# A change to a kernel

A Trainium2 kernel in Tile. Each change is traced through the code before it is run; then its result is given, and at the end why.

## The inputs

From the reference program:

~~~python
D_MODEL = 1024
BATCH = 1
SEQ = 256
DEPTH = 1
D_RNN = 1024
RNN_BLOCKS = 16
RNN_BW = D_RNN // RNN_BLOCKS
CONV_W = 4
LRU_C = 8.0
N_HEADS = 16
N_KV = 4
HEAD_DIM = 64
GROUP = N_HEADS // N_KV
WINDOW = 128
BLOCK_Q = 128
Q_DIM = N_HEADS * HEAD_DIM
KV_DIM = N_KV * HEAD_DIM
N_EXPERTS = 32
TOP_K = 4
D_FF = 1024
SWIGLU_LIMIT = 7.0
SWIGLU_ALPHA = 1.702
MOE_BLOCK = 128
EPS = 1e-6
SPLITS = (D_RNN, D_RNN, Q_DIM, KV_DIM, KV_DIM, D_MODEL, D_MODEL)
D_IN = sum(SPLITS)
DEPTH_2 = 2
GRID_W = 64
CTX_LEN = 256
CONV_CH = 512
CONV_WIDTH = 31
N_HEADS_2 = 8
V_DIM = 2 * HEAD_DIM
QK_W = N_HEADS_2 * 2 * HEAD_DIM
ATTN_W = N_HEADS_2 * V_DIM
Q_BLOCK = 128
ROPE_BASE = 10000.0
POOL_CH = 512
POOL_WINDOWS = (2, 4, 8, 16)
POOL_GROUP = POOL_CH // len(POOL_WINDOWS)
N_BRANCH = 3
D_FF_2 = -(-(8 * D_MODEL) // (3 * 256)) * 256
N_MOD = 6
COL_A = 0
COL_Q = COL_A + 2 * CONV_CH
COL_K = COL_Q + QK_W
COL_V = COL_K + QK_W
COL_P = COL_V + ATTN_W
COL_G = COL_P + POOL_CH
def setup_inputs(seed=0):
    out = dict(first_inputs(seed))
    for name, value in second_inputs(seed + 1).items():
        if name != "x":
            out[name + "_2"] = value
    return out
def setup_inputs(seed=0):
    import zlib
    import numpy as np
    out = dict(_drawn_inputs(seed))
    spreads = {}
    factors = {'norm_post_ffn': 3.899,
     'rg_b_a': 8.0,
     'rg_b_x': 8.0,
     'attn_sinks': 4.13,
     'router_b': 3.161,
     'moe_b1': 7.95,
     'moe_b2': 8.0,
     'g_pre_mix_2': 6.784,
     'g_post_mix_2': 7.201,
     'b_gate_2': 8.0,
     'conv_b_2': 8.0,
     'conv_ln_g_2': 8.0,
     'conv_ln_b_2': 8.0,
     'lam_q1_2': 8.0,
     'lam_k1_2': 8.0,
     'lam_q2_2': 4.056,
     'lam_k2_2': 4.667,
     'subln_g_2': 8.0,
     'g_pre_ffn_2': 5.383,
     'g_post_ffn_2': 7.511}
    for name, (base, spread) in spreads.items():
        noise = np.random.default_rng([zlib.crc32(name.encode()), seed]).standard_normal(out[name].shape)
        drawn = base * np.exp(spread * noise) if base else spread * noise
        out[name] = __import__('jax').numpy.asarray(drawn.astype(out[name].dtype))
    for name, factor in factors.items():
        out[name] = (out[name] * factor).astype(out[name].dtype)
    return out
~~~

## The kernel

This version passes the check below. Parts that the changes do not touch are left out, as marked.

~~~python
import math
from contextlib import ExitStack
import numpy as np
import concourse.bass as bass
import concourse.tile as tile
from concourse import mybir
F32 = mybir.dt.float32
F32R = mybir.dt.float32r
BF16 = mybir.dt.bfloat16
I32 = mybir.dt.int32
U32 = mybir.dt.uint32
AF = mybir.ActivationFunctionType
OP = mybir.AluOpType
AX = mybir.AxisListType
# ... lines 15 to 29 stand in the diff
    c = 2048 // kt
    return w.reshape(kt, 128, n // c, c // 128, 128).transpose(2, 1, 3, 0, 4).reshape(n // c, 128, 2048)
def _tm(w):
    k, n = w.shape
# ... lines 34 to 37 left out
def _consts():
    ident = np.eye(128, dtype=np.float32)
    t = np.arange(128)
    lower = (t[:, None] < t[None, :]).astype(np.float32)
    iota = np.broadcast_to(np.arange(128, dtype=np.float32), (128, 128))
    dist = (t[:, None] + 128 - np.arange(256)[None, :]).astype(np.float32)
    dist = np.where((dist >= 0) & (dist < 128), dist, np.float32(NEG)).astype(np.float32)
    dist = np.concatenate([dist, dist[:, 128:]], axis=1)
    rot = np.zeros((128, 128), np.float32)
    for m in range(128):
        if m % 32 < 16:
            rot[m + 16, m] = -1.0
        else:
            rot[m - 16, m] = 1.0
    inv = np.float32(10000.0) ** (-np.arange(0, 32, 2, dtype=np.float32) / np.float32(32))
    tok = np.arange(256)
    ang = np.zeros((64, 256), np.float32)
    for r in range(64):
        base = (tok // 64 if r < 32 else tok % 64).astype(np.float32)
        ang[r] = base * inv[r % 16]
    ang = np.concatenate([ang, ang], axis=0)
    cinv = []
    for w in WINS:
        lo = np.clip(tok - w // 2, 0, 256)
# ... lines 62 to 68 stand in the diff
        off[k] = (o, o + v.shape[1])
        o += v.shape[1]
    return np.ascontiguousarray(np.concatenate(list(parts.values()), axis=1).astype(np.float32)), off
_CST, _COFF = _consts()
def _layout(inputs):
    f = {k: np.asarray(v) for k, v in inputs.items()}
    cols, cw = {}, []
    n = 0
    def add(name, v):
        nonlocal n
        v = v.reshape(-1, 128).T
        cols[name] = (n, n + v.shape[1])
# ... lines 81 to 126 left out
        return np.repeat(b.reshape(3, 4, 1, 512), 32, axis=2).reshape(3, 128, 512)
# ... lines 128 to 144 left out
    w1 = f["moe_w1"][0].reshape(NE, 4, 2, 128, 2, 512, 2).transpose(0, 4, 1, 3, 2, 6, 5)
# ... lines 146 to 152 left out
    out["w_y2"] = np.stack([np.concatenate([_fm(f["w_attn_out_2"][l]), _fm(f["w_conv_out_2"][l]), _fm(f["w_pool_out_2"][l])])
                            for l in range(2)])
    out["wpg"] = f["w_pool_group_2"].transpose(0, 2, 1, 3).reshape(2, 128, 512)
    out["w_out2"] = np.stack([_tm(f["w_out_2"][l]) for l in range(2)])
    w = f["w_ffn_in_2"]
    out["w_f1"] = np.stack([_fm(w[l]) for l in range(2)])
    w = f["w_ffn_out_2"]
    out["w_f2a"] = np.stack([np.concatenate([_tm(w[l][0:1024]), _tm(w[l][1024:2048])]) for l in range(2)])
    out["w_f2b"] = np.stack([_tm(w[l][2048:2816]) for l in range(2)])
    return {k: np.ascontiguousarray(v) for k, v in out.items()}, cols, rows
def drain(gen):
    for _ in gen:
# ... lines 165 to 172 stand in the diff
                acc = 0.0
                break
class _Path:
# ... lines 176 to 187 stand in the diff
    def __init__(self, tc, ctx, A, cols, rows, dbg=None):
        self.tc, self.nc, self.A = tc, tc.nc, A
        self.V, self.S, self.G, self.T = tc.nc.vector, tc.nc.scalar, tc.nc.gpsimd, tc.nc.tensor
        self.coff, self.roff = cols, rows
        self.dbg = dbg
        self.px = _Path(self, ["a"], ["b"], "left")
        self.pc = _Path(self, ["c"], ["c"], "right")
        self.cp = ctx.enter_context(self.px.pool("const"))
        self.rawp = ctx.enter_context(self.px.pool("raw", RAW))
        self.hlp = ctx.enter_context(self.px.pool("hl", 4))
        self.dp = ctx.enter_context(tc.tile_pool(name="dram", bufs=1, space=bass.MemoryType.DRAM))
        self.pp = ctx.enter_context(tc.tile_pool(name="ps", bufs=1, space=PSUM))
        nc = self.nc
        ncol = A["cols"].shape[1]
        self.cols = self.cp.tile([128, ncol], F32, name="cols")
        nc.sync.dma_start(self.cols, A["cols"])
        self.pw = self.cp.tile([128, 1], F32, name="pw")
        self.V.memset(self.pw, -0.5)
        self.eps = self.cp.tile([128, 1], F32, name="eps")
# ... lines 207 to 212 stand in the diff
        t = pool.tile([128, b - a], F32, name="c_" + n)
        (eng or self.nc.sync).dma_start(t, self.A["cst"][:, a:b])
        return t
    def col(self, n, i=None):
        a, b = self.coff[n]
        return self.cols[:, a:b] if i is None else self.cols[:, a + i:a + i + 1]
    def row(self, pool, n):
        a, b = self.roff[n]
        t = pool.tile([128, b - a], F32, name="r_" + n)
        self.nc.sync.dma_start(t, self.A["rows"][:, a:b].to_broadcast([128, b - a]))
        return t
    def bank(self, tag):
# ... lines 225 to 231 stand in the diff
        return t
    def split(self, src, n=1024):
        h = self.hlp.tile([128, 1024], F32R, name="wh", tag="wh")
        l = self.hlp.tile([128, 1024], F32R, name="wl", tag="wl")
        self.S.activation(h[:, :n], src, AF.Copy)
        self.nsplit += 1
        e = self.G if self.pool_every and self.nsplit % self.pool_every == 0 else self.V
        e.tensor_sub(l[:, :n], src, h[:, :n].bitcast(F32))
        return h, l
    def fm(self, p, src, act, kt, use):
        raw = self.raw(src)
        nf = 8 // kt
        ps = None
        for half in range(2):
            wh, wl = self.split(raw[:, half * 1024:(half + 1) * 1024])
            for ft in range(nf):
# ... lines 248 to 251 left out
                for k in range(kt):
                    w = slice((ft * kt + k) * 128, (ft * kt + k) * 128 + 128)
                    ah, al = act(k)
                    self.T.matmul(o, wh[:, w], ah, start=(k == 0), stop=False)
                    self.T.matmul(o, wh[:, w], al, start=False, stop=False)
# ... lines 257 to 262 stand in the diff
        for k0 in range(0, kt, 4):
            n = min(4, kt - k0)
            hv.append(self.split(raw[:, k0 * 256:(k0 + n) * 256], n * 256))
        ps = p.psd().rearrange("p (a n) -> p a n", a=2)
        for t in range(2):
            for k in range(kt):
                wh, wl = hv[k // 4]
                w = slice((k % 4) * 256, (k % 4) * 256 + 256)
                ah, al = act(k)
                ah, al = ah[:, t * 128:(t + 1) * 128], al[:, t * 128:(t + 1) * 128]
                self.T.matmul(ps[:, t], ah, wh[:, w], start=(k == 0), stop=False)
# ... lines 274 to 279 stand in the diff
        self.S.activation(t, c, AF.Tanh, scale=0.5)
        self.V.scalar_tensor_tensor(s, t, 1.0, c, op0=OP.add, op1=OP.mult)
        self.V.tensor_scalar(s, s, 0.5, None, op0=OP.mult)
        return s
    def mod_group(self, st, wsrc, bsrc, g, modg, colT, parts, tag="c"):
        ps = self.bank(tag)
        for k in range(8):
            raw = self.raw(wsrc[k * 128:(k + 1) * 128, g * 2048:(g + 1) * 2048])
            for j in range(4):
                self.T.matmul(ps[32 * j:32 * j + 32, :], st[:, k, :], raw[:, 512 * j:512 * (j + 1)],
                              start=(k == 0), stop=(k == 7), tile_position=(0, 32 * j))
            if k < 7:
                yield 1
# ... lines 293 to 295 left out
        if g:
            h = slice(64 * g - 64, 64 * g)
            self.V.tensor_copy(modg[h], dst[h])
        pt = self.pst().rearrange("p (b j r) -> p b j r", b=4, j=4)
        for i in range(4):
            self.T.transpose(pt[:, i].rearrange("p j r -> p (j r)"), dst[:, i * 128:(i + 1) * 128], self.ident)
        for ct, r in zip(colT, parts):
# ... lines 303 to 316 left out
        self.G.tensor_tensor(r, r, self.pw.to_broadcast([128, n]), op=OP.pow)
# ... lines 318 to 324 left out
    def transposed(self, pool, x, r, use):
# ... lines 326 to 328 left out
        for k in range(0, 8, 2):
            pt = self.pst().rearrange("p (k t) -> p k t", k=2)
# ... lines 331 to 345 left out
    def res_chunk(self, pool, st, y, G, ps, c, acc=None):
        sl = slice(c * 256, (c + 1) * 256)
        jk = pool.tile([128, 256], BF16, name="rjk", tag="rjk", bufs=2)
        src = ps
        if acc is not None:
            self.V.tensor_add(acc[:, :, sl], acc[:, :, sl], ps)
            src = acc[:, :, sl]
# ... lines 353 to 357 left out
        self.V.reduce_sum(ss, st, axis=AX.X)
# ... lines 359 to 362 left out
        if self.dbg is not None and name in self.dbg:
            self.nc.sync.dma_start(self.dbg[name], ap)
    def block1(self, x):
        nc, tc, A, V, S, G, T = self.nc, self.tc, self.A, self.V, self.S, self.G, self.T
# ... lines 367 to 373 left out
            hl = sp.tile([128, 8, 256], F32R, name="hl")
# ... lines 375 to 540 left out
    def heads1(self, at, f, qf, kz, vt, yah, yal):
        V, S, T, G = self.V, self.S, self.T, self.G
# ... lines 543 to 555 left out
        V.tensor_tensor(m, m, sk, op=OP.max)
# ... lines 557 to 568 left out
        py = self.pst()
        for hb in range(2):
            pt = self.pst()
# ... lines 572 to 584 left out
    def moe(self, x):
        nc, tc, A, V, S, G, T = self.nc, self.tc, self.A, self.V, self.S, self.G, self.T
        modT = self.modT
        p = self.px
        with ExitStack() as es:
            sp = es.enter_context(p.pool("moe"))
            A2 = sp.tile([128, 8], F32, name="A2")
            B2 = modT[:, 24:32]
            V.scalar_tensor_tensor(A2, modT[:, 32:40], 1.0, self.col("npf"), op0=OP.add, op1=OP.mult)
            b1 = sp.tile([128, 512], F32, name="b1")
            nc.sync.dma_start(b1, A["b1"])
            xn = sp.tile([128, 2, 1024], F32, name="xn2")
            acc = sp.tile([128, 2, 1024], F32, name="acc")
            posm = sp.tile([128, 2, NE], F32, name="posm")
# ... lines 599 to 604 stand in the diff
                def use(k, ps):
                    for kk in range(2):
                        i = k + kk
                        S.activation(hT[:, i, :], ps[:, kk], AF.Identity, bias=B2[:, i:i + 1], scale=A2[:, i:i + 1])
                self.transposed(rp, x, r, use)
                for a in range(2):
                    V.tensor_scalar(xn[:, a], x[:, a], r[:, a:a + 1], None, op0=OP.mult)
                b2 = rp.tile([128, 1024], F32, name="b2")
                G.memset(b2, 0.0)
                nc.sync.dma_start(b2[0:NE, :], A["b2"])
# ... lines 615 to 620 stand in the diff
                one = rp.tile([128, 1], F32, name="ones")
                V.memset(one, 1.0)
                ones = one.to_broadcast([128, 128])
                for a in range(2):
                    ps = p.pss()
                    for k in range(8):
                        T.matmul(ps[:, 0:NE], hT[:, k, a * 128:(a + 1) * 128], rw[:, k, :], start=(k == 0), stop=(k == 7))
                    V.tensor_add(lg[:, a], ps[:, 0:NE], rb)
                    v8 = rp.tile([128, 8], F32, name="v8", tag="v8")
                    i8 = rp.tile([128, 8], U32, name="i8", tag="i8")
                    f8 = rp.tile([128, 8], F32, name="f8", tag="f8")
# ... lines 632 to 634 left out
                    oh = rp.tile([128, 4, NE], F32, name="oh", tag="oh")
# ... lines 636 to 644 left out
                    V.tensor_tensor(oh, oh, v8[:, 0:4, None].to_broadcast([128, 4, NE]), op=OP.mult)
                    V.reduce_sum(gate[:, a], oh.rearrange("p j e -> p e j"), axis=AX.X)
                pc = self.pst().rearrange("p (a n) -> p a n", a=4)
                T.matmul(pc[:, 0, 0:NE], low, mask[:, 0], start=True, stop=True)
                T.matmul(pc[:, 1, 0:NE], low, mask[:, 1], start=True, stop=False)
                T.matmul(pc[:, 1, 0:NE], ones, mask[:, 0], start=False, stop=True)
                T.matmul(pc[:, 2, 0:NE], ones, mask[:, 0], start=True, stop=False)
                T.matmul(pc[:, 2, 0:NE], ones, mask[:, 1], start=False, stop=True)
# ... lines 653 to 707 stand in the diff
                ef = tp.tile([128, 1], F32, name="oef")
                ei = tp.tile([128, 1], I32, name="oei")
# ... lines 710 to 727 stand in the diff
                for a in range(2):
# ... lines 729 to 744 stand in the diff
            self.dump("ff", acc)
            st = tp.tile([128, 2, 4], F32, name="rst")
            for c in range(4):
                self.res_chunk(tp, st, acc, g2, acc[:, :, c * 256:(c + 1) * 256], c)
            self.res_end(tp, st, acc, x)
        self.dump("x2", x)
    def gather(self, tp, xn, oh, og, A2, B2):
        V, S, T = self.V, self.S, self.T
        xg = tp.tile([128, 8, 128], F32, name="xg", tag="xg")
        for k in range(0, 8, 4):
            ps = self.pst().rearrange("p (k n) -> p k n", k=4)
            for kk in range(4):
                d = slice((k + kk) * 128, (k + kk + 1) * 128)
                for a in range(2):
                    T.matmul(ps[:, kk], xn[:, a, d], oh[:, a], start=(a == 0), stop=(a == 1))
            for kk in range(4):
                S.activation(xg[:, k + kk, :], ps[:, kk], AF.Identity, bias=B2[:, k + kk:k + kk + 1],
                             scale=A2[:, k + kk:k + kk + 1])
        ct = tp.tile([128, 2, 128], F32, name="ct", tag="ct")
        pt = self.pst()[:, 0:256].rearrange("p (a n) -> p a n", a=2)
        for a in range(2):
# ... lines 766 to 792 stand in the diff
            V.tensor_scalar(g, pg, 7.0, None, op0=OP.min)
            S.activation(t, g, AF.Tanh, scale=0.851)
            V.tensor_scalar(l, pl, 7.0, -7.0, op0=OP.min, op1=OP.max)
            V.scalar_tensor_tensor(t, t, 1.0, g, op0=OP.add, op1=OP.mult)
            V.scalar_tensor_tensor(t, l, 1.0, t, op0=OP.add, op1=OP.mult)
            pt = self.pst()
# ... lines 799 to 826 stand in the diff
        mT = mod["T"][1 if own else 0]
        nm = f"{'c' if own else 'x'}{l}"
        lam_init = 0.8 - 0.6 * math.exp(-0.3 * l)
        with ExitStack() as es:
            sp = es.enter_context(p.pool(nm))
            lam2 = sp.tile([128, 2], F32, name="lam2")
            with p.pool(nm + "lam") as lp:
# ... lines 834 to 837 left out
                V.reduce_sum(lam2, lamt, axis=AX.X)
# ... lines 839 to 846 left out
            c["cw"] = cw = sp.tile([128, CONVW * 4], F32, name="cw")
# ... lines 848 to 887 left out
    def ctx_kv(self, p, l, x, mod):
        A, V, S = self.A, self.V, self.S
        wi = A["w_in2"][l]
        mT = mod["T"][1]
        with p.pool(f"kv{l}") as hp:
# ... lines 893 to 902 left out
            with p.pool(f"kvs{l}") as kp:
                for ch in range(4):
                    kc = kp.tile([128, 2, 256], F32, name="kc", tag="kc")
# ... lines 906 to 914 left out
    def ffn(self, c, act, y, g, st):
        A, V, S, T = self.A, self.V, self.S, self.T
        l, p = c["l"], c["p"]
        w1 = A["w_f1"][l]
        with p.pool(c["nm"] + "f") as hp:
            for kg, (f0, f1) in enumerate(((0, 8), (8, 16), (16, 22))):
# ... lines 921 to 937 left out
                for ci in range(4):
                    src = A["w_f2a"][l][kg * 4 + ci] if kg < 2 else A["w_f2b"][l][ci]
# ... lines 940 to 950 left out
        V, T, G = self.V, self.T, self.G
        ps = self.pst()[:, 0:256]
        T.matmul(ps, self.rot, z, start=True, stop=True)
# ... lines 954 to 958 left out
    def mixer(self, c, act, sp, modg, r, st):
        nc, tc, A, V, S, G, T = self.nc, self.tc, self.A, self.V, self.S, self.G, self.T
# ... lines 961 to 966 left out
        with ExitStack() as es:
            cp = es.enter_context(p.pool(nm + "c"))
# ... lines 969 to 971 left out
            vp = es3.enter_context(p.pool(nm + "v"))
            o = []
            cv = []
            with ExitStack() as es2:
# ... lines 976 to 986 left out
                for ch in range(4):
# ... lines 988 to 1000 left out
                    def useq(_, ps):
                        for f in range(2):
                            q = qz[f]
                            parts = [(slice(0, 64), q[0:64, 0, :]), (slice(64, 128), q[64:128, 1, :])]
# ... lines 1005 to 1011 left out
                        for f in range(2):
                            o.append(op.tile([128, 256], F32, name="o", tag="o", bufs=9))
# ... lines 1014 to 1020 left out
                    if own:
                        self.spill(l, ch, kT, v)
# ... lines 1023 to 1030 stand in the diff
            def gate(tp, j, ch):
                def use(_, ps):
                    t = tp.tile([128, 2, 256], F32, name="tg", tag="tg", bufs=3)
# ... lines 1034 to 1038 left out
            def merge(ch, ps, first=False):
                t = ta.pop(ch)
                d = m[:, ch * 2:ch * 2 + 2, :]
                if first:
                    V.scalar_tensor_tensor(d, t, 1.0, ps, op0=OP.add, op1=OP.mult)
                else:
# ... lines 1045 to 1051 stand in the diff
                S.activation(oh[:, k, :], o[k], AF.Copy)
                ol.append(op.tile([128, 256], F32R, name="ol", tag="o", bufs=9))
                V.tensor_sub(ol[k], o[k], oh[:, k, :].bitcast(F32))
            for ch in range(4):
                gate(tp, 1, ch)
                yield 1
                self.fm(p, wy[ch], lambda k: (oh[:, k, :], ol[k]), 8, lambda _, ps, ch=ch: merge(ch, ps, True))
                yield 1
            cl_ = self.norm2(c, cv, ch_, cp)
            es3.close()
            with ExitStack() as es2:
                pp = es2.enter_context(p.pool(nm + "p"))
                ph, pl = yield from self.pool2(c, act, pp)
# ... lines 1065 to 1085 left out
    def head2(self, c, tp, f, q, kT, v, nk, of):
        V, S, T = self.V, self.S, self.T
# ... lines 1088 to 1093 left out
        for b in range(2):
# ... lines 1095 to 1097 left out
            if nk == 256:
# ... lines 1099 to 1102 left out
                src = [ps[:, 0], ps[:, 1]]
            else:
                src = []
# ... lines 1106 to 1115 left out
            pt = self.pst()
            for j in range(nkt):
                T.transpose(pt[:, j * 128:(j + 1) * 128], e[0][:, j * 128:(j + 1) * 128], self.ident)
            aT = tp.tile([128, nk], F32, name="aT2", tag="aT2")
# ... lines 1120 to 1128 left out
        pt = self.pst()
        for b in range(2):
            T.transpose(pt[:, b * 128:(b + 1) * 128], o[:, b], self.ident)
        S.activation(of, pt[:, 0:256], AF.Copy, scale=sub)
    def conv2(self, c, i, act, w, cp, tp):
        A, V, S, G = self.A, self.V, self.S, self.G
        l, p, cw = c["l"], c["p"], c["cw"]
        wi = A["w_in2"][l]
        ts = tp.tile([128, 2, 256], F32, name="cg", tag="cg")
# ... lines 1138 to 1144 stand in the diff
            for f in range(2):
                k = i * 2 + f
                wk = cp.tile([128, 256], F32, name="wv", tag="wv", bufs=5)
# ... lines 1148 to 1155 stand in the diff
        yield 1
# ... lines 1157 to 1162 stand in the diff
        ps = p.pss()[:, 0:256]
        for k in range(4):
# ... lines 1165 to 1167 left out
        ps = p.pss()[:, 0:256]
        for k in range(4):
            sq = cp.tile([128, 256], F32, name="lsq", tag="lsq", bufs=2)
            S.activation(sq, w[k], AF.Square)
            T.matmul(ps, ones, sq, start=(k == 0), stop=(k == 3))
        r = cp.tile([128, 256], F32, name="lr")
        S.activation(r, ps, AF.Sqrt, bias=self.eps)
        V.reciprocal(r, r)
        wl = []
        for k in range(4):
# ... lines 1178 to 1183 left out
            wl.append(cp.tile([128, 256], F32R, name="wvl", tag="wv", bufs=5))
            V.scalar_tensor_tensor(wl[k], t, 0.5, wh[:, k, :].bitcast(F32), op0=OP.mult, op1=OP.subtract)
        return wl
    def pool2(self, c, act, cp):
        nc, A, V, S, G, T = self.nc, self.A, self.V, self.S, self.G, self.T
# ... lines 1189 to 1191 left out
        pl = cp.tile([128, 4, 256], F32R, name="pl")
# ... lines 1193 to 1208 left out
                        r2 = cp.tile([128, 272], F32, name="pr", tag="pr", bufs=2)
# ... lines 1210 to 1224 left out
    def mods(self, st, w, b, modg, T, parts, gs=(0, 1, 2)):
        for g in gs:
            yield from self.mod_group(st, w, b, g, modg, T, parts)
    def run(self, out):
        nc, A, V = self.nc, self.A, self.V
        cp, dp = self.cp, self.dp
# ... lines 1231 to 1243 left out
        for l in range(2):
            mods.append(dict(g=cp.tile([128, 512], F32, name=f"mg{l}"),
# ... lines 1246 to 1250 left out
        with self.px.pool("modp", 1) as self.modp:
            drain(self.mods(st1, A["w_ada"], A["bmod"][0], self.modg, [self.modT], [0], (0,)))
            def side_a():
                yield from self.mods(st1, A["w_ada"], A["bmod"][0], self.modg, [self.modT], [0], (1, 2))
                yield from mod_steps(0)
            side = side_a()
            drive(self.block1(x), side, 1.3)
# ... lines 1258 to 1266 stand in the diff
        with self.px.pool("modp2", 1) as self.modp:
# ... lines 1268 to 1273 stand in the diff
def kernel(**inputs):
    import concourse.bacc as _bacc
    from concourse.bass_utils import run_bass_kernel_spmd as _run
    arrays, cols, rows = _layout(inputs)
    nc = _bacc.Bacc("TRN2", target_bir_lowering=False, num_devices=1)
    A, feed = {}, {}
    for name, a in arrays.items():
        A[name] = nc.dram_tensor(f"in_{name}_dram", a.shape, mybir.dt.from_np(a.dtype), kind="ExternalInput").ap()
# ... lines 1282 to 1287 left out
~~~

## The check

Each version is built for the chip and then run in the instruction-level simulator with its race detector on. The run must end, and the outputs must be finite and agree with the reference within bounds. A version can fail by a data race, a semaphore race, a deadlock, NaN or inf, wrong values, a read of memory that it has not written, or a refusal by the build. The simulator fills memory that was never written with NaN and refuses most reads of bytes that still belong to an earlier tile. Tile gives a tile its slot at its first write; tiles of one tag take their slots in the order in which the code first writes them, while other ready work may be reordered; a deadlock over slots is found when the kernel is built.

## Change 1, to the kernel above

~~~diff
--- before.py
+++ after.py
@@ -15,15 +15,25 @@
 PSUM = bass.MemoryType.PSUM
 EPS = 1e-6
 NE = 32
-CAP = 64
+SOLOS = [[0], [1]]
+PAIRS = [[r, r + 1] for r in range(2, 16, 2)]
+QUADS = [[r, r + 1, r + 2, r + 3] for r in range(16, 32, 4)]
+CREDIT = {1: 0.0, 2: 0.25, 4: 0.75}
 BLK = 128
+SETS = QUADS + PAIRS + SOLOS
+CAPS = [0] * NE
+for _s in SETS:
+    for _r in _s:
+        CAPS[_r] = 128 // len(_s)
 NEG = 1e30
 HEADS = 16
 CONVW = 31
 WINS = (2, 4, 8, 16)
 RAW = 5
-RATIO_B = 0.46
 RATIO_C = 0.6
+START_B = 6
+PRE_C = (8, 12, 4, 2)
+POOL_EVERY = 4
 def _fm(w):
     k, n = w.shape
     kt = k // 128
@@ -62,7 +72,13 @@
         hi = np.clip(tok + w // 2, 0, 256)
         cinv.append(np.float32(1.0) / (hi - lo).astype(np.float32))
     cinv = np.broadcast_to(np.concatenate(cinv), (128, 1024))
-    parts = dict(ident=ident, lower=lower, iota=iota, dist=dist, rot=rot,
+    p32 = (t[:, None] % 32 == np.arange(32)[None, :]).astype(np.float32)
+    blk = (t[:, None] // 32 == np.arange(4)[None, :]).astype(np.float32)
+    ecol = np.where(t < NE, t, 0)[:, None].astype(np.float32)
+    key = np.broadcast_to(np.float32(NE - 1) - np.arange(NE, dtype=np.float32), (128, NE))
+    caps = np.broadcast_to(np.array(CAPS, np.float32), (128, NE))
+    rank = np.concatenate([p32, blk, ecol, key, caps], axis=1)
+    parts = dict(ident=ident, rank=rank, lower=lower, iota=iota, dist=dist, rot=rot,
                  cos=np.cos(ang), sin=np.sin(ang), cinv=cinv)
     off, o = {}, 0
     for k, v in parts.items():
@@ -165,8 +181,8 @@
         pass
 def drive(main, side, ratio):
     acc = 0.0
-    for _ in main:
-        acc += ratio
+    for w in main:
+        acc += ratio * w
         while acc >= 1.0:
             acc -= 1.0
             if next(side, None) is None:
@@ -176,12 +192,16 @@
     def __init__(self, k, dense, score, side):
         self.k, self.dense, self.score, self.side = k, dense, score, side
         self.nd = self.ns = 0
+        self.later, self.rate = [], 6
     def psd(self):
         self.nd += 1
         return self.k.bank(self.dense[self.nd % len(self.dense)])
     def pss(self):
         self.ns += 1
         return self.k.bank(self.score[self.ns % len(self.score)])
+    def spread(self, n=None):
+        for _ in range(len(self.later) if n is None else min(n, len(self.later))):
+            self.later.pop(0)()
     def pool(self, name, bufs=1):
         return self.k.tc.tile_pool(name=name, bufs=bufs, side=self.side, reuse_waits="tile")
 class _Kernel:
@@ -207,6 +227,7 @@
         self.V.memset(self.eps, EPS)
         self.ident = self.cst(self.cp, "ident")
         self.nsplit = 0
+        self.ahead = []
         self.pool_every = 0
     def cst(self, pool, n, eng=None):
         a, b = _COFF[n]
@@ -225,7 +246,11 @@
         return self.pp.tile([128, 512], F32, name="ps_" + tag, tag=tag, bufs=2)
     def pst(self):
         return self.bank("t")
+    def prefetch(self, srcs):
+        self.ahead = [self.load(s) for s in srcs]
     def raw(self, src):
+        return self.ahead.pop(0) if self.ahead else self.load(src)
+    def load(self, src):
         t = self.rawp.tile([128, 2048], F32, name="raw", tag="raw")
         n = src.shape[-1]
         self.nc.sync.dma_start(t[:, :n], src)
@@ -257,6 +282,7 @@
                     self.T.matmul(o, wl[:, w], ah, start=False, stop=(k == kt - 1))
                 if f % 2 == 1:
                     use(f - 1, ps)
+        p.spread(p.rate)
     def tm(self, p, src, act, kt, use):
         raw = self.raw(src)
         hv = []
@@ -274,6 +300,7 @@
                 self.T.matmul(ps[:, t], al, wh[:, w], start=False, stop=False)
                 self.T.matmul(ps[:, t], ah, wl[:, w], start=False, stop=(k == kt - 1))
         use(ps)
+        p.spread(p.rate)
     def silu_cols(self, pool, c, n, name):
         t = pool.tile([128, n], F32, name=name + "t")
         s = pool.tile([128, n], F32, name=name + "s")
@@ -599,6 +626,9 @@
             gate = sp.tile([128, 2, NE], F32, name="gate")
             cnt = sp.tile([128, NE], F32, name="cnt")
             iota = self.cst(sp, "iota")
+            Sq = sp.tile([128, 4, NE], F32, name="Sq")
+            idf = sp.tile([128, NE], F32, name="idf")
+            ids = sp.tile([128, NE], I32, name="ids")
             with p.pool("rt") as rp:
                 r = self.row_rstd(rp, x)
                 hT = rp.tile([128, 8, 256], F32, name="hT")
@@ -615,6 +645,7 @@
                 rw = rp.tile([128, 8, NE], F32, name="rw")
                 nc.sync.dma_start(rw, A["rw"].rearrange("p (k e) -> p k e", k=8))
                 low = self.cst(rp, "lower")
+                rk = self.cst(rp, "rank")
                 rb = self.row(rp, "rb")
                 lg = rp.tile([128, 2, NE], F32, name="lg")
                 mask = rp.tile([128, 2, NE], F32, name="mask")
@@ -653,55 +684,87 @@
                 V.tensor_copy(cnt, pc[:, 2, 0:NE])
                 V.scalar_tensor_tensor(posm, pc[:, 0:2, 0:NE], 1.0, mask, op0=OP.add, op1=OP.mult)
                 V.tensor_scalar(posm, posm, -1.0, None, op0=OP.add)
-                gT = rp.tile([128, 256], F32, name="gT")
+                key = rp.tile([128, NE], F32, name="key")
+                tmp = rp.tile([128, NE], F32, name="ktmp")
+                kcol = rp.tile([128, 3], F32, name="kcol")
+                V.scalar_tensor_tensor(key, cnt, float(NE), rk[:, 37:69], op0=OP.mult, op1=OP.add)
+                V.tensor_mul(tmp, key, rk[:, 0:32])
+                V.reduce_sum(kcol[:, 0:1], tmp, axis=AX.X)
+                V.tensor_scalar(tmp, key, kcol[:, 0:1], None, op0=OP.is_gt)
+                V.reduce_sum(kcol[:, 1:2], tmp, axis=AX.X)
+                V.tensor_mul(tmp, cnt, self.ident[:, 0:NE])
+                V.reduce_sum(kcol[:, 2:3], tmp, axis=AX.X)
+                S4 = rp.tile([128, NE], F32, name="S4")
+                V.tensor_scalar(S4, iota[:, 0:NE], kcol[:, 1:2], None, op0=OP.is_equal)
+                for i in range(4):
+                    V.tensor_scalar(Sq[:, i, :], S4, rk[:, 32 + i:33 + i], None, op0=OP.mult)
+                pr = self.pst().rearrange("p (a n) -> p a n", a=4)
+                T.matmul(pr[:, 0, 0:NE], rk[:, 36:37].to_broadcast([128, 128]), S4, start=True, stop=True)
+                T.matmul(pr[:, 1, 0:NE], kcol[:, 2:3].to_broadcast([128, 128]), S4, start=True, stop=True)
+                V.tensor_copy(idf, pr[:, 0, 0:NE])
+                V.tensor_copy(ids, pr[:, 0, 0:NE])
+                V.tensor_sub(cnt, pr[:, 1, 0:NE], rk[:, 69:101])
+                gT = rp.tile([128, 2, 256], F32, name="gT")
                 G.memset(gT, 0.0)
-                pt = self.pst()
+                pt = self.pst().rearrange("p (i t) -> p i t", i=2)
                 for a in range(2):
-                    T.transpose(pt[0:NE, a * 128:(a + 1) * 128], gate[:, a, :], self.ident)
-                V.tensor_copy(gT[0:NE, :], pt[0:NE, 0:256])
+                    T.transpose(pt[0:NE, 0, a * 128:(a + 1) * 128], gate[:, a, :], self.ident)
+                    T.transpose(pt[0:NE, 1, a * 128:(a + 1) * 128], posm[:, a, :], self.ident)
+                V.tensor_copy(gT[0:NE], pt[0:NE])
+                pr = self.pst().rearrange("p (a n) -> p a n", a=4)
+                for a in range(2):
+                    for i in range(2):
+                        T.matmul(pr[:, 2 * i + a, 0:NE], gT[:, i, a * 128:(a + 1) * 128], S4, start=True, stop=True)
+                V.tensor_copy(gate, pr[:, 0:2, 0:NE])
+                V.tensor_copy(posm, pr[:, 2:4, 0:NE])
                 for a in range(2):
                     for n in range(2):
                         ps = p.pss()
-                        T.matmul(ps, gT[:, a * 128:(a + 1) * 128], b2[:, n * 512:(n + 1) * 512], start=True, stop=True)
+                        T.matmul(ps, gT[:, 0, a * 128:(a + 1) * 128], b2[:, n * 512:(n + 1) * 512], start=True, stop=True)
                         S.activation(acc[:, a, n * 512:(n + 1) * 512], ps, AF.Copy)
             es2 = ExitStack()
             tp = es2.enter_context(p.pool("moet", 2))
             ov = sp.tile([128, 2, NE], F32, name="ov")
-            for i, c in enumerate((CAP, CAP + BLK)):
+            for i, c in enumerate((0, BLK)):
                 V.tensor_scalar(ov[:, i], cnt, float(c), None, op0=OP.is_gt)
             nb = sp.tile([128, 1], F32, name="nb")
             V.reduce_sum(nb, ov, axis=AX.XY)
             nbi = sp.tile([128, 1], I32, name="nbi")
             V.tensor_copy(nbi, nb)
-            for q in range(NE // 2):
-                oh = tp.tile([128, 2, 2, CAP], F32, name="ohg", tag="ohg")
-                og = tp.tile([128, 2, 2, CAP], F32, name="og", tag="og")
-                es_ = slice(2 * q, 2 * q + 2)
+            for _ in range(START_B):
+                yield 1
+            for rs in SETS:
+                n = len(rs)
+                m = 128 // n
+                oh = tp.tile([128, 2, n, m], F32, name="ohg", tag="ohg")
+                og = tp.tile([128, 2, n, m], F32, name="og", tag="og", bufs=1)
+                r0, r1 = rs[0], rs[-1] + 1
                 for a in range(2):
-                    V.tensor_tensor(oh[:, a], iota[:, None, 0:CAP].to_broadcast([128, 2, CAP]),
-                                    posm[:, a, es_, None].to_broadcast([128, 2, CAP]), op=OP.is_equal)
-                    V.tensor_tensor(og[:, a], oh[:, a], gate[:, a, es_, None].to_broadcast([128, 2, CAP]), op=OP.mult)
+                    V.tensor_tensor(oh[:, a], iota[:, None, 0:m].to_broadcast([128, n, m]),
+                                    posm[:, a, r0:r1, None].to_broadcast([128, n, m]), op=OP.is_equal)
+                    V.tensor_tensor(og[:, a], oh[:, a], gate[:, a, r0:r1, None].to_broadcast([128, n, m]), op=OP.mult)
                 oh = oh.rearrange("p a e n -> p a (e n)")
                 og = og.rearrange("p a e n -> p a (e n)")
                 xg, ct = self.gather(tp, xn, oh, og, A2, B2)
-                yield from self.experts(tp, [2 * q, 2 * q + 1], xg, b1, 64,
-                                        lambda e, c: A["w1"][e * 8 + c], lambda e, c: A["w2"][e * 4 + c],
-                                        lambda e, i: self.ident[:, i * NE + e:i * NE + e + 1].to_broadcast([128, 64]),
-                                        ct, acc)
+                sel = tp.tile([128, 4, n, m], F32, name="sel", tag="sel", bufs=1)
+                for i in range(4):
+                    G.tensor_copy(sel[:, i], Sq[:, i, r0:r1, None].to_broadcast([128, n, m]))
+                sel = sel.rearrange("p i e n -> p i (e n)")
+                ee = [nc.sync.value_load(ids[0:1, r:r + 1], min_val=0, max_val=NE - 1) for r in rs]
+                yield from self.experts(tp, self.rawp, ee, xg, b1, m,
+                                        sel, ct, acc)
             es2.close()
             self.moe_ctx = es.pop_all()
-            self.moe_state = (xn, acc, posm, gate, cnt, iota, b1, A2, B2, nbi)
+            self.moe_state = (xn, acc, posm, gate, cnt, iota, b1, A2, B2, nbi, idf)
     def moe_rest(self, x):
         nc, tc, A, V, S, G, T = self.nc, self.tc, self.A, self.V, self.S, self.G, self.T
-        xn, acc, posm, gate, cnt, iota, b1, A2, B2, nbi = self.moe_state
+        xn, acc, posm, gate, rem, iota, b1, A2, B2, nbi, idf = self.moe_state
         p = self.px
         with self.moe_ctx as es:
             tp = es.enter_context(p.pool("moeo"))
             n = nc.values_load(nbi[0:1, 0:1], min_val=0, max_val=2 * NE)
-            base = tp.tile([128, NE], F32, name="base")
-            V.memset(base, float(CAP))
-            rem = tp.tile([128, NE], F32, name="rem")
-            V.tensor_scalar(rem, cnt, -float(CAP), None, op0=OP.add)
+            base = self.cst(tp, "rank")[:, 69:101]
+            rk = self.cst(tp, "rank")
             with tc.For_i(0, n, 1):
                 v8 = tp.tile([128, 8], F32, name="ov8")
                 i8 = tp.tile([128, 8], U32, name="oi8")
@@ -710,18 +773,15 @@
                 V.max(v8, rem)
                 V.max_index(i8, v8, rem)
                 V.tensor_copy(ef, i8[:, 0:1])
-                V.tensor_copy(ei, i8[:, 0:1])
-                e = nc.sync.value_load(ei[0:1, 0:1], min_val=0, max_val=NE - 1)
                 one = tp.tile([128, NE], F32, name="oone")
                 V.tensor_scalar(one, iota[:, 0:NE], ef, None, op0=OP.is_equal)
-                tmp = tp.tile([128, 3, NE], F32, name="otmp")
+                tmp = tp.tile([128, 6, NE], F32, name="otmp")
                 red = tp.tile([128, 6], F32, name="ored")
-                for i, src in enumerate((posm[:, 0], posm[:, 1], base)):
+                for i, src in enumerate((posm[:, 0], posm[:, 1], base, gate[:, 0], gate[:, 1], idf)):
                     V.tensor_mul(tmp[:, i], one, src)
-                V.reduce_sum(red[:, 0:3], tmp, axis=AX.X)
-                for i, src in enumerate((gate[:, 0], gate[:, 1])):
-                    V.tensor_mul(tmp[:, i], one, src)
-                V.reduce_sum(red[:, 3:5], tmp[:, 0:2], axis=AX.X)
+                V.reduce_sum(red, tmp, axis=AX.X)
+                V.tensor_copy(ei, red[:, 5:6])
+                e = nc.sync.value_load(ei[0:1, 0:1], min_val=0, max_val=NE - 1)
                 V.tensor_scalar(red[:, 0:2], red[:, 0:2], red[:, 2:3], None, op0=OP.subtract)
                 oh = tp.tile([128, 2, BLK], F32, name="oohg")
                 og = tp.tile([128, 2, BLK], F32, name="oog")
@@ -729,16 +789,13 @@
                     V.tensor_scalar(oh[:, a], iota, red[:, a:a + 1], None, op0=OP.is_equal)
                     V.tensor_scalar(og[:, a], oh[:, a], red[:, 3 + a:4 + a], None, op0=OP.mult)
                 xg, ct = self.gather(tp, xn, oh, og, A2, B2)
-                pt = self.pst()
-                T.transpose(pt[0:NE, 0:128], one, self.ident)
+                S4 = tp.tile([128, 1], F32, name="oS4")
                 sel = tp.tile([128, 4, 128], F32, name="osel")
-                G.memset(sel, 0.0)
-                for i in range(4):
-                    V.tensor_copy(sel[i * NE:(i + 1) * NE, i, :], pt[0:NE, 0:128])
-                drain(self.experts(tp, [0], xg, b1, BLK,
-                                   lambda _, c: A["w1"][bass.ds(e * 8 + c, 1)].rearrange("a p n -> p (a n)"),
-                                   lambda _, c: A["w2"][bass.ds(e * 4 + c, 1)].rearrange("a p n -> p (a n)"),
-                                   lambda _, i: sel[:, i, :], ct, acc))
+                V.tensor_scalar(tmp[:, 0], iota[:, 0:NE], red[:, 5:6], None, op0=OP.is_equal)
+                V.tensor_mul(tmp[:, 0], tmp[:, 0], rk[:, 0:32])
+                V.reduce_sum(S4, tmp[:, 0], axis=AX.X)
+                V.tensor_scalar(sel, rk[:, 32:36, None].to_broadcast([128, 4, 128]), S4, None, op0=OP.mult)
+                drain(self.experts(tp, tp, [e], xg, b1, BLK, sel, ct, acc))
                 V.scalar_tensor_tensor(rem, one, -float(BLK), rem, op0=OP.mult, op1=OP.add)
                 V.scalar_tensor_tensor(base, one, float(BLK), base, op0=OP.mult, op1=OP.add)
             g2 = self.gain_row(tp, self.modg, 2, 0, A["post"][1:2])
@@ -766,27 +823,48 @@
             T.transpose(pt[:, a], og[:, a], self.ident)
         V.tensor_copy(ct, pt)
         return xg, ct
-    def experts(self, tp, es, xg, b1, m, w1, w2, sel, ct, acc):
-        V, S, T = self.V, self.S, self.T
+    def weights(self, pool, src, es, i):
+        nc = self.nc
+        def at(e):
+            return src[bass.ds(e, 1)].rearrange("a p n -> p (a n)")
+        if len(es) < 4:
+            ts = []
+            for e in es:
+                t = pool.tile([128, 2048], F32, name="raw", tag="raw")
+                nc.sync.dma_start(t, at(e * (src.shape[0] // NE) + i))
+                ts.append(t)
+            for j in range(2):
+                yield [t[:, j * 1024:(j + 1) * 1024] for t in ts]
+        else:
+            for j in range(2):
+                ts = []
+                for k, e in enumerate(es):
+                    if k % 2 == 0:
+                        t = pool.tile([128, 2048], F32, name="raw", tag="raw")
+                    h = t[:, (k % 2) * 1024:(k % 2) * 1024 + 1024]
+                    nc.sync.dma_start(h, at(e * (src.shape[0] // NE) + i)[:, j * 1024:(j + 1) * 1024])
+                    ts.append(h)
+                yield ts
+    def experts(self, tp, rawp, es, xg, b1, m, sel, ct, acc):
+        V, S, T, A = self.V, self.S, self.T, self.A
+        n = len(es)
+        credit = CREDIT[n] if n == 4 else CREDIT[n] / 2
         aT = tp.tile([128, 8, 128], F32, name="aT", tag="aT", bufs=1)
         for hf in range(2):
             pg = self.bank("a")
             pl = self.bank("a")
-            for i, e in enumerate(es):
-                r = slice(i * m, (i + 1) * m)
-                for j, ps in enumerate((pg, pl)):
-                    T.matmul(ps[r], sel(e, 2 * hf + j), b1, start=True, stop=False, tile_position=(0, i * m))
+            for j, ps in enumerate((pg, pl)):
+                T.matmul(ps, sel[:, 2 * hf + j], b1, start=True, stop=False)
+            k = 0
             for kc in range(4):
-                raws = [self.raw(w1(e, hf * 4 + kc)) for e in es]
-                for kk in range(2):
-                    k = kc * 2 + kk
+                for ws in self.weights(rawp, A["w1"], es, hf * 4 + kc):
                     for ps, o in ((pg, 0), (pl, 512)):
-                        for i in range(len(es)):
-                            T.matmul(ps[i * m:(i + 1) * m], xg[:, k, i * m:(i + 1) * m],
-                                     raws[i][:, kk * 1024 + o:kk * 1024 + o + 512], start=False, stop=(k == 7),
-                                     tile_position=(0, i * m))
-                if kc < 3:
-                    yield 1
+                        for i in range(n):
+                            T.matmul(ps[i * m:(i + 1) * m], xg[:, k, i * m:(i + 1) * m], ws[i][:, o:o + 512],
+                                     start=False, stop=(k == 7), tile_position=(0, i * m))
+                    k += 1
+                    if k < 8:
+                        yield credit
             g = tp.tile([128, 512], F32, name="eg", tag="eg", bufs=1)
             t = tp.tile([128, 512], F32, name="et", tag="et", bufs=1)
             l = tp.tile([128, 512], F32, name="el", tag="el", bufs=1)
@@ -799,28 +877,27 @@
             for f in range(4):
                 T.transpose(pt[:, f * 128:(f + 1) * 128], t[:, f * 128:(f + 1) * 128], self.ident)
             S.activation(aT[:, hf * 4:hf * 4 + 4, :], pt.rearrange("p (f n) -> p f n", f=4), AF.Copy, scale=0.5)
-            yield 1
+            yield credit
         py = [self.bank("b") for _ in range(2)]
+        f = 0
         for fc in range(4):
-            raws = [self.raw(w2(e, fc)) for e in es]
-            for ff in range(2):
-                f = fc * 2 + ff
-                for n in range(2):
-                    for i in range(len(es)):
-                        T.matmul(py[n][i * m:(i + 1) * m], aT[:, f, i * m:(i + 1) * m],
-                                 raws[i][:, ff * 1024 + n * 512:ff * 1024 + n * 512 + 512], start=(f == 0), stop=(f == 7),
-                                 tile_position=(0, i * m))
-            if fc < 3:
-                yield 1
+            for ws in self.weights(rawp, A["w2"], es, fc):
+                for h in range(2):
+                    for i in range(n):
+                        T.matmul(py[h][i * m:(i + 1) * m], aT[:, f, i * m:(i + 1) * m], ws[i][:, h * 512:(h + 1) * 512],
+                                 start=(f == 0), stop=(f == 7), tile_position=(0, i * m))
+                f += 1
+                if f < 8:
+                    yield credit
         y = tp.tile([128, 1024], F32, name="ey", tag="ey", bufs=1)
-        for n in range(2):
-            S.activation(y[:, n * 512:(n + 1) * 512], py[n], AF.Copy)
+        for h in range(2):
+            S.activation(y[:, h * 512:(h + 1) * 512], py[h], AF.Copy)
         for a in range(2):
-            for n in range(2):
+            for h in range(2):
                 ps = self.pst()
-                T.matmul(ps, ct[:, a, :], y[:, n * 512:(n + 1) * 512], start=True, stop=True)
-                V.tensor_add(acc[:, a, n * 512:(n + 1) * 512], acc[:, a, n * 512:(n + 1) * 512], ps)
-        yield 1
+                T.matmul(ps, ct[:, a, :], y[:, h * 512:(h + 1) * 512], start=True, stop=True)
+                V.tensor_add(acc[:, a, h * 512:(h + 1) * 512], acc[:, a, h * 512:(h + 1) * 512], ps)
+        yield credit
     def layer(self, p, l, x, mod, own, end=None):
         nc, tc, A, V, S, G, T = self.nc, self.tc, self.A, self.V, self.S, self.G, self.T
         r = 16 if own else 0
@@ -1023,8 +1100,8 @@
                     yield 1
                     self.fm(p, wi[4 + ch], act, 8, useq)
                     yield 1
-                    if ch == 2:
-                        yield from self.conv2(c, 0, act, cv, cp, vp)
+                    if ch in (0, 2):
+                        yield from self.conv2(c, ch // 2, act, cv, cp, vp)
             m = sp.tile([128, 4 * nb, 512], F32, name="m", tag="my").rearrange("p a n -> p (a n)")[:, 0:2048]
             m = m.rearrange("p (k t) -> p k t", k=8)
             ta = {}
@@ -1045,7 +1122,6 @@
                     V.scalar_tensor_tensor(t, t, 1.0, ps, op0=OP.add, op1=OP.mult)
                     V.tensor_add(d, d, t)
             tp = es3.enter_context(p.pool(nm + "ot"))
-            yield from self.conv2(c, 1, act, cv, cp, vp)
             oh = tp.tile([128, 8, 256], F32R, name="oh")
             ol = []
             for k in range(8):
@@ -1138,7 +1214,7 @@
         def use1(_, ps):
             S.activation(ts, ps, AF.Tanh, scale=0.5)
         def use2(_, ps):
-            u = tp.tile([128, 2, 286], F32, name="u", tag="u")
+            u = tp.tile([128, 2, 286], F32, name="u", tag="u", bufs=2)
             G.memset(u[:, :, 0:15], 0.0)
             G.memset(u[:, :, 271:286], 0.0)
             V.scalar_tensor_tensor(u[:, :, 15:271], ts, 1.0, ps, op0=OP.add, op1=OP.mult)
@@ -1148,8 +1224,10 @@
                 w.append(wk)
                 V.tensor_scalar(wk, u[:, f, 0:256], cw[:, k:k + 1], self.col(f"cb2{l}", k), op0=OP.mult, op1=OP.add)
                 for j in range(1, CONVW):
-                    V.scalar_tensor_tensor(wk, u[:, f, j:j + 256], cw[:, j * 4 + k:j * 4 + k + 1], wk,
-                                           op0=OP.mult, op1=OP.add)
+                    def tap(u=u, f=f, j=j, k=k, wk=wk):
+                        V.scalar_tensor_tensor(wk, u[:, f, j:j + 256], cw[:, j * 4 + k:j * 4 + k + 1], wk,
+                                               op0=OP.mult, op1=OP.add)
+                    p.later.append(tap)
         self.fm(p, wi[2 + i], act, 8, use1)
         yield 1
         self.fm(p, wi[i], act, 8, use2)
@@ -1157,6 +1235,7 @@
     def norm2(self, c, w, wh, cp):
         V, S, T = self.V, self.S, self.T
         l, p = c["l"], c["p"]
+        p.spread()
         one = cp.tile([128, 1], F32, name="ones2")
         V.memset(one, 1.0 / 512)
         ones = one.to_broadcast([128, 128])
@@ -1258,9 +1337,11 @@
             drain(side)
         xcd = dp.tile([128, 2, 1024], F32, name="xcd")
         side = self.layer(self.pc, 0, ctx, mods[0], True, end=xcd)
-        drive(self.moe(x), side, RATIO_B)
+        drive(self.moe(x), side, 1.0)
         drain(side)
+        self.prefetch([A["w_in2"][0][ch] for ch in PRE_C])
         self.moe_rest(x)
+        self.pool_every = POOL_EVERY
         def side_c():
             yield from mod_steps(1)
             yield from self.ctx_kv(self.pc, 1, xcd, mods[1])
@@ -1268,6 +1349,7 @@
             side = side_c()
             drive(self.layer(self.px, 0, x, mods[0], False), side, RATIO_C)
             drain(side)
+        self.pool_every = POOL_EVERY
         self.px.score = ["b", "c"]
         drain(self.layer(self.px, 1, x, mods[1], False))
         nc.sync.dma_start(out.rearrange("o (a p) d -> p (o a) d", p=128), x)
~~~

### Trace

1. Hunks in order.
- Constants: `SETS` is 4 quads, 7 pairs and 2 solos; `CAPS` is 128/n per rank; `CAP` and `RATIO_B` go.
- `_consts`: new `rank` block, 32+4+1+32+32 = 101 columns.
- `drive`: weighs each yield by its value.
- `_Path`: `later`, `rate`, `spread`.
- `_Kernel`: `ahead`, `prefetch`, `load`; `raw` pops `ahead` first. `fm` and `tm` end with `p.spread(p.rate)`.
- `moe`: `Sq`, `idf`, `ids`, rank sorting through PSUM tag "t", `cnt` becomes the remainder, groups of 1, 2 or 4.
- `moe_rest`: two `self.cst(tp, "rank")` tiles in pool "moeo", `S4`, `sel`, weights from `tp` tag "raw".
- `weights`/`experts`: runtime expert ids, credits, tags "a", "b", "t".
- `mixer`/`conv2`/`norm2`: conv halves at ch 0 and 2, `u` bufs=2, taps deferred.
- `run`: ratio 1.0, prefetch of four slabs, `pool_every` 4.

2. Column offsets of `rank`. p32 is 0:32, blk 32:36, ecol 36:37, key 37:69, caps 69:101. The code reads `rk[:, 0:32]`, `rk[:, 32 + i:33 + i]`, `rk[:, 36:37]`, `rk[:, 37:69]` and `rk[:, 69:101]`. All agree.

3. Does the sorting give a permutation? Key = 32·cnt + (31−e), at most 256·32+31, exact in fp32 and distinct. `kcol[:,0]` is the key of expert p%32, and the `is_gt` sum counts larger keys, ranks 0 to 31. `S4[p,r]` is 1 where rank(p%32)=r. For `idf` ecol is zero at rows 32 and up; for the counts `cnt * ident[:, 0:32]` is zero there too. `gT` is memset before its first 32 rows are filled, so the gate and posm products count each expert once. posm −1 passes as −1.

4. Are the operands legal? The PSUM reads by V have one PSUM input each: `V.tensor_sub(cnt, pr[:, 1, 0:NE], rk[:, 69:101])` has its other input in SBUF. `G.tensor_copy(sel[:, i], Sq...)` is SBUF only. `pt[0:NE, 0, ...]` and `pt[0:NE, 1, ...]` fill 512 columns, one bank. Transposes put gate at i=0 and posm at i=1, and `pr[:, 2 * i + a]` gives 0:2 for gate and 2:4 for posm. Consistent.

5. PSUM flags in `experts`. `T.matmul(ps, sel[:, 2 * hf + j], b1, start=True, stop=False)` covers all 128 partitions and 512 columns, setting every quadrant's bits. The quad matmuls then write 32-partition strips with start=False and add. For `py`, each strip starts at f==0 in its own quadrant for n=4, or two quadrants for n=2. The Trainium skill's PSUM page states that `first_mm` clears only the bank × quadrants written, so strips do not clear each other.

6. `weights` for a quad: j=0 takes a tile at k=0 and k=2, halves filled by four DMAs; j=1 two more. At most two are live per yield, with five slots. For pairs two tiles, for solos one. In `moe_rest` es=[e], pool bufs=1: one tile is used by both halves, then replaced; the slot is free once the matmuls are done.

7. Deferred taps. For i=0, `u` is written and 2×30 closures are queued; `fm`'s trailing `p.spread` runs 6 at a time. `u` has 2 slots and only two calls per layer, and `norm2` begins with `p.spread()`, which empties the list before `w` is read. Default arguments bind u, f, j, k and wk, so no late-binding error occurs. `es3.close()` follows norm2, so `vp` holds `u` until the taps have been issued.

8. Overflow loop. `V.tensor_scalar(ov[:, i], cnt, ...)` with c = 0 and 128 counts overflow blocks on the remainder; `rem` = `cnt` starts as count minus cap. `base` must start as the caps row and grow by 128, and is read in the loop as a source for `tmp`. Solo counts reach 256, remainder 128, one block. The arithmetic closes.

9. How do `base` and `rk` get memory? `base = self.cst(tp, "rank")[:, 69:101]`, then `rk = self.cst(tp, "rank")`. `cst` does `pool.tile([128, b - a], F32, name="c_" + n)` with no tag, so both tiles are called "c_rank". A tile without a tag takes its name as the tag. If the tag were the local variable `t` instead, "lower", "rank" and the `row` tile in pool "rt" would all collide as well, in code where `low` outlives the later loads. So the name it is. Pool "moeo" comes from `p.pool("moeo")`, bufs=1: one slot.

10. Trace of that slot. The first DMA writes c_rank tile 1 and takes the slot. The second DMA is the first write of tile 2 and needs the slot, so it waits for tile 1's release, which depends on all its accessors. These include `V.tensor_mul(tmp[:, i], one, src)` with `src` = base, and `V.scalar_tensor_tensor(base, one, float(BLK), base, ...)`, both inside `tc.For_i(0, n, 1)`. The same loop body reads `rk[:, 0:32]` and `rk[:, 32:36, None]`, tile 2, and the loop stands after the second DMA. Tile 2 waits for the loop, and the loop waits for tile 2: a cycle, present whatever n is at run time. The build finds it. In the removed code `base` and `rem` had separate names, so the cycle is new.

11. Prefetch order. `ahead` holds wi[8], wi[12], wi[4], wi[2] in four of the five raw slots; `moe_rest` weights use `tp`, so they do not pop. But `raw` pops regardless of `src`, and `mod_group` also calls `self.raw`. In the layer, `yield 1` precedes and follows the q `fm`, giving at least 2·0.6 = 1.2, so a side step can run before conv2's wi[2] is popped. `mod_steps(1)` is left out; if its first step reaches `mod_group`, it pops a layer slab and the values are wrong. Possible, but later than the build.

12. Ranking. The slot cycle of step 10 is certain on every schedule, given that a tile's name serves as its tag, and is met while building. The prefetch mix-up would come only in a run. The forecast is a deadlock over the "c_rank" slot in pool "moeo".

Verdict before the run: it deadlocks (chance of passing: 15 in 100).

### Result

The version deadlocked.

~~~text
DeadlockException: Deadlock detected!
Tile wh_13833 (needed by I-13835, InstActivation from kernel.py::261) is waiting for a slot of tag 'wh' (without tag= or offset=, a tile's tag is its name) of pool 'hl' (bufs=4); all of that tag's slots are held by wh_13695, wh_13724, wh_13775, wh_13779.
Tile c_rank_13325 (needed by I-13326, InstDMACopy from kernel.py::235) is waiting for a slot of tag 'c_rank' (without tag= or offset=, a tile's tag is its name) of pool 'moeo' (bufs=1); all of that tag's slots are held by c_rank_13323.
Tile raw_14349 (needed by I-14350, InstDMACopy from kernel.py::256) is waiting for a slot of tag 'raw' (without tag= or offset=, a tile's tag is its name) of pool 'raw' (bufs=5); all of that tag's slots are held by raw_13304, raw_14055, raw_14115, raw_14194, raw_14283.
If the tiles on a line above must be live at the same time, raise bufs= for their tag or give some of them another tag.
  line 1366, in kernel: with tile.TileContext(nc) as tc, ExitStack() as ctx:
~~~

## Trying a fix

Step 10 found the "c_rank" cycle: c_rank_13325 waits for the one slot of pool 'moeo' that c_rank_13323, `base`, holds. The wh line follows, since the layer's matmuls need the `x` that `moe_rest` writes. The raw line also bears out step 11. `prefetch` loads four slabs, yet only one holder, raw_13304, is numbered below c_rank_13323; the other four are later loads. Two prefetched slabs should still be held, one for the stalled split at wh_13833 and one behind it. So one was popped and freed without `split`, likely by `mod_group`, whose matmuls read `raw` directly. The repair is to give `moe_rest` one rank tile, with `base` as its columns 69:101, disjoint from the 0:36 read through `rk`, and keep the side's loads off `ahead`. Sharing the tile costs no space, unlike a second tag; `self.load` in `mod_group` leaves the queue to the layer.

~~~diff
--- before.py
+++ after.py
@@ -312,5 +312,5 @@
         ps = self.bank(tag)
         for k in range(8):
-            raw = self.raw(wsrc[k * 128:(k + 1) * 128, g * 2048:(g + 1) * 2048])
+            raw = self.load(wsrc[k * 128:(k + 1) * 128, g * 2048:(g + 1) * 2048])
             for j in range(4):
                 self.T.matmul(ps[32 * j:32 * j + 32, :], st[:, k, :], raw[:, 512 * j:512 * (j + 1)],
@@ -764,6 +764,6 @@
             tp = es.enter_context(p.pool("moeo"))
             n = nc.values_load(nbi[0:1, 0:1], min_val=0, max_val=2 * NE)
-            base = self.cst(tp, "rank")[:, 69:101]
             rk = self.cst(tp, "rank")
+            base = rk[:, 69:101]
             with tc.For_i(0, n, 1):
                 v8 = tp.tile([128, 8], F32, name="ov8")
~~~

One rank tile in "moeo" leaves no second claimant for its slot, and the loop's updates of columns 69:101 touch none that `rk` reads. The four prefetched slabs then go to k, v, q and the first conv half, in the order of `PRE_C`, with the fifth raw slot free for `mod_group`. The left-out layer lines could still pop in another order, and a fault in space or values may have been hidden by the deadlock. Chance of passing: 82 in 100.

The patched version passed the check.

The run confirms that the two hunks together build and pass; neither was tested alone, and the patched version was not run on a chip. Sharing one tile cures the slot fault for the check, adds no ordering and keeps the whole change. That a side step popped a slab rests partly on left-out lines and is not proven. `fm` and `tm` on the side path still call `raw`, which pops whatever `src` is; a test of the path in `raw` would cover them too.

## Why change 1 failed

The message states the deciding rule: a tile without `tag=` or `offset=` takes its name as its tag. In an SBUF pool with `bufs=1`, two tiles of one such name that pass no `bufs=` of their own cannot be live together. Before the change `base` and `rem` were tiles of different names, each with its own slot, and `moe_rest` loaded no constants. The queue has a rule of its own: a slab popped without regard to `src` is right only if every caller pops in the order of the prefetch. Before the change `raw` always loaded its own `src`.

On a chip. The build stops while the instructions are being ordered, so no program exists and nothing reaches a chip.

The trace in hindsight. Steps 9 and 10 decided it, and both hold. Step 9 rested on a name serving as the tag, inferred from code whose other tiles would collide; the message now states that rule. The message lines on 'wh' and 'raw' were not forecast. The possible second fault, in step 11, leaned on the left-out `mod_steps(1)` and was never run by itself, because the build stopped first. The patched version removes that path: `mod_group` calls `self.load`, so it cannot pop a prefetched slab.

To carry over. When a change calls a helper that names its tile from its argument, count the calls with the same argument on the same pool against its `bufs`. If more of their results must be live at once than there are slots, the build deadlocks; a loop that uses both an early result and a later one keeps both live.
